# Softmax tail of the diagonal-dot kernel: last batch group's sums moved to accumulating fp32 matmuls, overflow test moved to ScalarE and GpSimd, exponentials kept in the result tile

A Trainium2 kernel in Tile, reviewed for correctness before it was run.

## The reference

~~~python
import numpy as np
def setup_inputs():
    B, N, D = 8, 4096, 512
    return {
        "x": np.random.randn(B, N, D).astype(np.float32),
        "y": np.random.randn(B, N, D).astype(np.float32),
    }
def reference(x, y):
    gram = np.matmul(x, y.transpose(0, 2, 1))
    diag = np.diagonal(gram, axis1=1, axis2=2)
    diag = diag - diag.max(axis=-1, keepdims=True)
    exp = np.exp(diag)
    return (exp / exp.sum(axis=-1, keepdims=True)).astype(np.float32)
import numpy as _np_drawn
_drawn = setup_inputs
def setup_inputs():
    _np_drawn.random.seed(257031952)
    return _drawn()
~~~

## The kernel before

This version passed the check below.

~~~python
from contextlib import ExitStack
import concourse.bass as bass
import concourse.tile as tile
from concourse import bass_utils, mybir
from concourse import bass_isa
from concourse._compat import with_exitstack
@with_exitstack
def kernel_body(
    ctx: ExitStack,
    tc: tile.TileContext,
    x: bass.AP,
    y: bass.AP,
    out: bass.AP,
):
    nc = tc.nc
    ctx.enter_context(tc.manual_schedule())
    f32 = mybir.dt.float32
    Alu = mybir.AluOpType
    Act = mybir.ActivationFunctionType
    X = mybir.AxisListType.X
    B, N, D = x.shape
    P = nc.NUM_PARTITIONS
    G = 32
    Q = P // G
    C = N // G
    R = 32
    K = 6
    W = 2
    F = 17
    V = 8
    L = 320
    TOP = 1e30
    S = B // Q * (C // R)
    xv = x.rearrange("(s b) (j c) d -> s (b j) c d", b=Q, j=G)
    yv = y.rearrange("(s b) (j c) d -> s (b j) c d", b=Q, j=G)
    ov = out.rearrange("(s b) (j c) -> s (b j) c", b=Q, j=G)
    big = ctx.enter_context(tc.tile_pool(name="big", bufs=1))
    small = ctx.enter_context(tc.tile_pool(name="small", bufs=1))
    xs = [big.tile([P, R * D + i], f32, name=f"xs{i}") for i in range(2)]
    ys = big.tile([P, R * D + 1], f32, name="ys")
    side = big.tile([P, K * D], f32, name="side")
    psum = ctx.enter_context(tc.tile_pool(name="psum", bufs=1, space=bass.MemoryType.PSUM))
    diag = [small.tile([P, C + i], f32, name=f"diag{i}") for i in range(B // Q)]
    res = [small.tile([P, C], f32, name=f"res{i}") for i in range(B // Q)]
    exp0 = small.tile([P, C], f32, name="exp0")
    parts = small.tile([P, 5], f32, name="parts")
    ones = small.tile([P, 1], f32, name="ones")
    nc.gpsimd.memset(ones, 1.0)
    def columns(t, r0, n):
        c0 = t % (C // R) * R + r0
        return slice(c0, c0 + n)
    def rows(tile_, r0, n):
        return tile_[:, r0 * D : (r0 + n) * D].rearrange("p (r d) -> p r d", d=D)
    def dots_of(t, r0, n):
        return diag[t * R // C][:, columns(t, r0, n)]
    def load(tile_, view, t, r0, n):
        nc.sync.dma_start(out=rows(tile_, r0, n), in_=view[t * R // C, :, columns(t, r0, n), :])
    def load_x(t, r0, n):
        load(xs[t % 2], xv, t, r0, n)
    def load_y(t, r0, n):
        load(ys, yv, t, r0, n)
    def products(t, r0, n, yt):
        xt = rows(xs[t % 2], r0, n)
        nc.vector.tensor_tensor(out=xt, in0=xt, in1=yt, op=Alu.mult)
    def sums(t, r0, n):
        nc.vector.tensor_reduce(out=dots_of(t, r0, n), in_=rows(xs[t % 2], r0, n), axis=X, op=Alu.add)
    def sums_act(t, r0, n):
        for r in range(r0, r0 + n):
            row = xs[t % 2][:, r * D : (r + 1) * D]
            nc.scalar.activation(out=row, in_=row, func=Act.Copy, accum_out=dots_of(t, r, 1))
    def dot(t, e0, n, got):
        xt = xs[t % 2][:, e0 : e0 + n]
        nc.vector.scalar_tensor_tensor(
            out=xt, in0=xt, scalar=1.0, in1=ys[:, e0 : e0 + n], op0=Alu.mult, op1=Alu.mult, accum_out=got
        )
    def over_quadrant(name, column, op, negate=False):
        got = small.tile([P, 1], f32, name=name)
        nc.vector.tensor_reduce(
            out=got, in_=column.to_broadcast([P, G]), axis=X, op=op, negate=negate, apply_transpose=True
        )
        return got
    def largest(out, d):
        nc.vector.tensor_reduce(out=out, in_=d, axis=X, op=Alu.max)
    def exps(i, d):
        mxp = small.tile([P, 1], f32, name=f"mxp{i}")
        largest(mxp, d)
        nmx = over_quadrant(f"nmx{i}", mxp, Alu.max, negate=True)
        sump = small.tile([P, 1], f32, name=f"sump{i}")
        nc.scalar.activation(out=res[i], in_=diag[i][:, :C], func=Act.Exp, bias=nmx, scale=1.0, accum_out=sump)
        return sump
    def normalize(i, sump):
        total = over_quadrant(f"sum{i}", sump, Alu.add)
        rc = small.tile([P, 1], f32, name=f"rc{i}")
        nc.vector.reciprocal(out=rc, in_=total)
        nc.vector.tensor_single_scalar(out=res[i], in_=res[i], scalar=rc, op=Alu.mult)
    nc.vector.addr_align(128, offset=0, max_nops=0)
    nc.scalar.addr_align(128, offset=0, max_nops=0)
    for _ in range(5):
        nc.sync.drain()
    for t in range(S - 2):
        if t == 0:
            load_x(t, 0, 2)
        load_x(t, 2 if t == 0 else 0, R - 2 if t == 0 else R)
        load_y(t, 0, R)
        nc.scalar.activation(out=side, in_=ys[:, (R - K) * D : R * D], func=Act.Copy)
        if t == C // R:
            normalize(0, sump)
        products(t, 0, R - K, rows(ys, 0, R - K))
        products(t, R - K, K, rows(side, 0, K))
        sums(t, 0, R - W)
        sums_act(t, R - W, W)
        if t == C // R - 1:
            sump = exps(0, diag[0])
    t = S - 2
    load_x(t, 0, R)
    for r0, n in ((0, F), (F, R - F)):
        load_y(t, r0, n)
        products(t, r0, n, rows(ys, r0, n))
    sums(t, R - V, V)
    sums_act(t, 0, R - V)
    t += 1
    H = C - R
    largest(diag[1][:, C:], diag[1][:, :H])
    nm0 = over_quadrant("nm0", diag[1][:, C:], Alu.max, negate=True)
    nc.vector.memset(ys[:, R * D : R * D + 1], 1.0)
    def exps_ahead(c0, c1, part):
        nc.scalar.activation(
            out=exp0[:, c0:c1], in_=diag[1][:, c0:c1], func=Act.Exp, bias=nm0, scale=1.0, accum_out=part
        )
    exps_ahead(0, H, parts[:, 0:1])
    x1, y1, done = 0, 0, 0
    for i, (n, m) in enumerate(((15, F), (8, 8), (5, 4), (2, 2))):
        for tile_, view, r0, k in ((xs[t % 2], xv, x1, n), (ys, yv, y1, m)):
            load(tile_, view, t, r0, k)
            if tile_ is ys:
                y1 += m
            else:
                x1 += n
            while done < min(x1, y1):
                dot(t, done * D, D, dots_of(t, done, 1))
                done += 1
        if i < 3:
            exps_ahead(H + x1 - n, H + x1, parts[:, i + 1 : i + 2])
    E = R * D
    cut = E - L
    tail = xv[t * R // C].rearrange("p c d -> p (c d)")
    o = columns(t, 0, R).start * D
    nc.sync.dma_start(out=xs[t % 2][:, x1 * D : cut], in_=tail[:, o + x1 * D : o + cut])
    load_y(t, y1, R - y1)
    nc.sync.dma_start(out=xs[t % 2][:, cut:E], in_=tail[:, o + cut : o + E])
    for p, n in ((0, G), (G, G), (2 * G, G), (3 * G, G)):
        nc.sync.dma_start(out=ov[0, p : p + n, :], in_=res[0][p : p + n, :])
    dot(t, (R - 2) * D, D, dots_of(t, R - 2, 1))
    exps_ahead(C - 4, C - 1, parts[:, 4:5])
    others = small.tile([P, 1], f32, name="others")
    nc.scalar.activation(out=parts, in_=parts, func=Act.Copy, accum_out=others)
    dot(t, (R - 1) * D, D - L, xs[t % 2][:, E:])
    dot(t, cut, L + 1, dots_of(t, R - 1, 1))
    exps_ahead(C - 1, C, None)
    mxp = small.tile([P, 1], f32, name="mxp")
    largest(mxp, diag[1][:, H:])
    sump = small.tile([P, 1], f32, name="sump")
    nc.vector.tensor_tensor(out=sump, in0=exp0[:, C - 1 :], in1=others, op=Alu.add)
    total = over_quadrant("total", sump, Alu.add)
    rc = small.tile([P, 1], f32, name="rc")
    nc.vector.reciprocal(out=rc, in_=total)
    nc.vector.tensor_single_scalar(out=res[1], in_=exp0, scalar=rc, op=Alu.mult)
    nc.scalar.dma_start(out=ov[1], in_=res[1])
    all_ = psum.tile([1, 1], f32, name="all_")
    nc.tensor.matmul(all_, lhsT=sump, rhs=ones, start=True, stop=True)
    fits = small.tile([1, 1], mybir.dt.int32, name="fits")
    nc.vector.tensor_single_scalar(out=fits, in_=all_, scalar=TOP, op=Alu.is_lt)
    nmx = over_quadrant("nmx", mxp, Alu.max, negate=True)
    sumx = small.tile([P, 1], f32, name="sumx")
    resx = small.tile([P, C], f32, name="resx")
    nc.scalar.activation(out=resx, in_=diag[1][:, :C], func=Act.Exp, bias=nmx, scale=1.0, accum_out=sumx)
    totalx = over_quadrant("totalx", sumx, Alu.add)
    rcx = small.tile([P, 1], f32, name="rcx")
    nc.vector.reciprocal(out=rcx, in_=totalx)
    nc.vector.tensor_single_scalar(out=resx, in_=resx, scalar=rcx, op=Alu.mult)
    fit = nc.values_load(fits, engines=(mybir.EngineType.SP,), min_val=0, max_val=1)
    with tc.If(fit == 0):
        nc.sync.dma_start(out=ov[1], in_=resx)
_INS = ['x', 'y']
_OUTS = [((8, 4096), 'float32')]
def kernel(**inputs):
    import numpy as _np
    import concourse.bacc as _bacc
    import concourse.tile as _tile
    from concourse import mybir as _mybir
    from concourse.bass_utils import run_bass_kernel_spmd as _run
    nc = _bacc.Bacc("TRN2", target_bir_lowering=False, num_devices=1)
    arrays, args = {}, []
    for name in _INS:
        a = _np.ascontiguousarray(inputs[name])
        if a.dtype.kind in "iu":
            a = a.astype(_np.int64)
        arrays[f"in_{name}_dram"] = a
        args.append(nc.dram_tensor(f"in_{name}_dram", a.shape, _mybir.dt.from_np(a.dtype), kind="ExternalInput").ap())
    for i, (shape, dtype) in enumerate(_OUTS):
        dt = _mybir.dt.from_np(_np.dtype(dtype))
        args.append(nc.dram_tensor(f"out_{i}_dram", shape, dt, kind="ExternalOutput").ap())
    with _tile.TileContext(nc) as tc:
        kernel_body(tc, *args)
    r = _run(nc, [arrays], core_ids=[0])
    got = tuple(r.results[0][f"out_{i}_dram"] for i in range(len(_OUTS)))
    return got[0]
~~~

## The change

The change shortens the chain after the last dot product. Partial exponential sums are multiplied early by a block-diagonal matrix of ones, `quads`, into a PSUM column `total`. Only the last column's contribution is then added by a second accumulating matmul, so VectorE goes straight to the reciprocal. The all-partition sum `every` is built the same way, and its comparison against `TOP` moves off VectorE. The exponentials are written directly to `res[1]` and scaled there, which frees the space of `exp0`.

~~~diff
--- before.py
+++ after.py
@@ -41,12 +41,22 @@
     side = big.tile([P, K * D], f32, name="side")
     psum = ctx.enter_context(tc.tile_pool(name="psum", bufs=1, space=bass.MemoryType.PSUM))
     diag = [small.tile([P, C + i], f32, name=f"diag{i}") for i in range(B // Q)]
     res = [small.tile([P, C], f32, name=f"res{i}") for i in range(B // Q)]
-    exp0 = small.tile([P, C], f32, name="exp0")
+    def column(name):
+        return small.tile([P, 1], f32, name=name)
     parts = small.tile([P, 5], f32, name="parts")
-    ones = small.tile([P, 1], f32, name="ones")
+    others = column("others")
+    ones = column("ones")
     nc.gpsimd.memset(ones, 1.0)
+    every = psum.tile([1, 1], f32, name="every")
+    whole = small.tile([1, 1], f32, name="whole")
+    fits = small.tile([1, 1], mybir.dt.int32, name="fits")
+    quads = small.tile([P, P], f32, name="quads")
+    nc.gpsimd.memset(quads, 0.0)
+    for q in range(Q):
+        nc.gpsimd.memset(quads[q * G : (q + 1) * G, q * G : (q + 1) * G], 1.0)
+    total = psum.tile([P, 1], f32, name="total")
     def columns(t, r0, n):
         c0 = t % (C // R) * R + r0
         return slice(c0, c0 + n)
     def rows(tile_, r0, n):
@@ -124,9 +134,9 @@
     nm0 = over_quadrant("nm0", diag[1][:, C:], Alu.max, negate=True)
     nc.vector.memset(ys[:, R * D : R * D + 1], 1.0)
     def exps_ahead(c0, c1, part):
         nc.scalar.activation(
-            out=exp0[:, c0:c1], in_=diag[1][:, c0:c1], func=Act.Exp, bias=nm0, scale=1.0, accum_out=part
+            out=res[1][:, c0:c1], in_=diag[1][:, c0:c1], func=Act.Exp, bias=nm0, scale=1.0, accum_out=part
         )
     exps_ahead(0, H, parts[:, 0:1])
     x1, y1, done = 0, 0, 0
     for i, (n, m) in enumerate(((15, F), (8, 8), (5, 4), (2, 2))):
@@ -151,32 +161,30 @@
     for p, n in ((0, G), (G, G), (2 * G, G), (3 * G, G)):
         nc.sync.dma_start(out=ov[0, p : p + n, :], in_=res[0][p : p + n, :])
     dot(t, (R - 2) * D, D, dots_of(t, R - 2, 1))
     exps_ahead(C - 4, C - 1, parts[:, 4:5])
-    others = small.tile([P, 1], f32, name="others")
     nc.scalar.activation(out=parts, in_=parts, func=Act.Copy, accum_out=others)
+    nc.tensor.matmul(total, lhsT=quads, rhs=others, start=True, stop=False)
+    nc.tensor.matmul(every, lhsT=others, rhs=ones, start=True, stop=False)
     dot(t, (R - 1) * D, D - L, xs[t % 2][:, E:])
     dot(t, cut, L + 1, dots_of(t, R - 1, 1))
     exps_ahead(C - 1, C, None)
-    mxp = small.tile([P, 1], f32, name="mxp")
+    mxp = column("mxp1")
     largest(mxp, diag[1][:, H:])
-    sump = small.tile([P, 1], f32, name="sump")
-    nc.vector.tensor_tensor(out=sump, in0=exp0[:, C - 1 :], in1=others, op=Alu.add)
-    total = over_quadrant("total", sump, Alu.add)
-    rc = small.tile([P, 1], f32, name="rc")
+    nc.tensor.matmul(total, lhsT=quads, rhs=res[1][:, C - 1 :], start=False, stop=True)
+    nc.tensor.matmul(every, lhsT=res[1][:, C - 1 :], rhs=ones, start=False, stop=True)
+    rc = column("rc1")
     nc.vector.reciprocal(out=rc, in_=total)
-    nc.vector.tensor_single_scalar(out=res[1], in_=exp0, scalar=rc, op=Alu.mult)
+    nc.vector.tensor_single_scalar(out=res[1], in_=res[1], scalar=rc, op=Alu.mult)
+    nc.scalar.activation(out=whole, in_=every, func=Act.Copy)
+    nc.gpsimd.tensor_single_scalar(out=fits, in_=whole, scalar=TOP, op=Alu.is_lt)
     nc.scalar.dma_start(out=ov[1], in_=res[1])
-    all_ = psum.tile([1, 1], f32, name="all_")
-    nc.tensor.matmul(all_, lhsT=sump, rhs=ones, start=True, stop=True)
-    fits = small.tile([1, 1], mybir.dt.int32, name="fits")
-    nc.vector.tensor_single_scalar(out=fits, in_=all_, scalar=TOP, op=Alu.is_lt)
-    nmx = over_quadrant("nmx", mxp, Alu.max, negate=True)
-    sumx = small.tile([P, 1], f32, name="sumx")
+    nmx = over_quadrant("nmx1", mxp, Alu.max, negate=True)
+    sumx = column("sumx")
     resx = small.tile([P, C], f32, name="resx")
     nc.scalar.activation(out=resx, in_=diag[1][:, :C], func=Act.Exp, bias=nmx, scale=1.0, accum_out=sumx)
     totalx = over_quadrant("totalx", sumx, Alu.add)
-    rcx = small.tile([P, 1], f32, name="rcx")
+    rcx = column("rcx")
     nc.vector.reciprocal(out=rcx, in_=totalx)
     nc.vector.tensor_single_scalar(out=resx, in_=resx, scalar=rcx, op=Alu.mult)
     fit = nc.values_load(fits, engines=(mybir.EngineType.SP,), min_val=0, max_val=1)
     with tc.If(fit == 0):
~~~

## The check

The check is the build for the chip, then a run in the instruction-level simulator with its race detector on. The run must end, and the outputs must be finite and agree with the reference within bounds. The ways it can end:

A. it passes
B. a data race: two accesses to the same memory (SBUF, PSUM or DRAM) that nothing orders, a PSUM bank conflict among them
C. a semaphore race: a wait that different increments can meet, or an increment or clear that is not ordered with a wait and can change what the wait sees
D. deadlock or hang: instructions wait on each other for ever, whether the build finds the cycle, the simulator stops, or the run times out
E. NaN or inf turns up in an output or on the way
F. wrong values: finite, but they differ from the reference by more than the check allows
G. a read of memory that was never written or still holds another tile's data, or an access out of bounds
H. the build refuses the kernel: no space, an operand or instruction that the hardware rules do not allow, or a check of the builder such as low-precision accumulation
I. the chip stops the program with an error

## The review, before the run

**PSUM groups (most suspect at first sight).** Two accumulation groups are open together: `total` start, `every` start, `total` stop, `every` stop. The Trainium skill's PSUM page says that a starting matmul clears the written-bits of its whole 2 KiB bank in the quadrants it writes. Sharing a bank would therefore lose the first `total` product. `every` and `total` are separate tiles with different names in a `bufs=1` pool, and PSUM tiles are padded to a bank. They take two of eight banks, so neither start clears the other. VectorE reading `total` while TensorE writes `every` is also not a bank conflict.

**Matrix shape and meaning.** `lhsT=quads` is [128,128] and `rhs=others` is [128,1], giving [128,1]. `quads` is symmetric with four 32×32 blocks of ones, so partition m receives the sum over its own quadrant, which is one batch (G=32). `every` uses [128,1] against [128,1], as the old `all_` did. All operands are fp32 and the weights are 0 or 1.

**Initialisation.** `quads` is zeroed whole, then blocks at partitions 0, 32, 64 and 96 are set, all on GpSimd. The block memsets overwrite what the whole one zeroed, and Tile tracks and orders these overlapping writes. `parts` has five columns: column 0 from `exps_ahead(0, H, ...)`, columns 1 to 3 from the loop (96–110, 111–118, 119–123), column 4 from 124–126. Column 127 enters through the second matmuls. No column is missed or counted twice.

**`res[1]` in place.** ScalarE writes every column, and TensorE reads `res[1][:, C - 1 :]` twice. VectorE then overwrites the tile with `tensor_single_scalar(out=res[1], in_=res[1], scalar=rc, ...)`. The reciprocal only waits for the `total` matmul. The later `every` matmul also reads that column, so the overwrite needs its own wait on TensorE. Tile tracks that write-after-read on the same tile, and `tc.manual_schedule()` fixes only the order. The output DMA follows the scaling, and nothing writes `res[1]` afterwards.

**Deadlock.**
- ScalarE runs the last exponential, then `whole` (waits for TensorE), then the output DMA (waits for VectorE), then `resx` (waits for `nmx1`).
- VectorE runs the last dots, `largest`, the reciprocal (waits for TensorE), the scaling, then `nmx1`.
- TensorE waits only for ScalarE and the early memsets. GpSimd waits for `whole`, and SP waits for `fits`.
- No cycle appears.

**Space.** The large tiles take 65536 + 65540 + 65540 + 12288 = 208904 bytes per partition, close to the roughly 208 KiB usable, so growth would matter. `exp0` (512 bytes) leaves and `quads` (512 bytes) enters. The tiles of one to five columns fall from 18 to 17. The total does not grow.

**Names.** `mxp1`, `rc1` and `nmx1` do not collide with the `0` versions. `normalize` has its own local `total`, and `over_quadrant` its own parameter `column`, so neither shadowing does harm.

**Engine rules.** GpSimd never touches PSUM: ScalarE first copies `every` into `whole`. The comparison has an immediate scalar, fp32 input and int32 output, as on VectorE before. Whether the builder accepts that form on GpSimd is a new operand rule, and it deserves the least trust.

**Numerics.** The dots have a standard deviation near 22.6. The last 1024 samples of a batch could exceed the first 3072's maximum by perhaps 20, and exp(20) is about 5e8. That is far below 1e30 and fp32 overflow, so no infinity meets a zero weight in `quads`. The fallback is not taken. On a chip an infinity would turn other batches' `total` into NaN, but `every` would fail the test and `resx` would replace the output.

**Output order.** The conditional store to `ov[1]` and the ScalarE store keep the arrangement that passed.

Chances: A 89%, B 2%, C 1%, D 1%, E 1%, F 2%, G 1%, H 3%, I 0%.

Forecast: A

## The result

The version passed the check. It also gave the right result on a Trainium2 chip.

## An earlier try

An earlier version of this change was refused by the build:

~~~text
ValueError: I-254 (InstTensorScalarPtr): ins[0], tensor 'all__85', is in PSUM, which the Pool engine (nc.gpsimd) cannot read or write, and the compiler refuses it. Issue this instruction on nc.vector or nc.scalar, or give it a tensor in SBUF
  line 209, in kernel: kernel_body(tc, *args)
  line 177, in kernel_body: nc.gpsimd.tensor_single_scalar(out=fits, in_=all_, scalar=TOP, op=Alu.is_lt)
~~~

From that version to this one:

~~~diff
--- before.py
+++ after.py
@@ -42,16 +42,20 @@
     psum = ctx.enter_context(tc.tile_pool(name="psum", bufs=1, space=bass.MemoryType.PSUM))
     diag = [small.tile([P, C + i], f32, name=f"diag{i}") for i in range(B // Q)]
     res = [small.tile([P, C], f32, name=f"res{i}") for i in range(B // Q)]
-    exp0 = small.tile([P, C], f32, name="exp0")
+    def column(name):
+        return small.tile([P, 1], f32, name=name)
     parts = small.tile([P, 5], f32, name="parts")
-    ones = small.tile([P, 1], f32, name="ones")
+    others = column("others")
+    ones = column("ones")
     nc.gpsimd.memset(ones, 1.0)
+    every = psum.tile([1, 1], f32, name="every")
+    whole = small.tile([1, 1], f32, name="whole")
+    fits = small.tile([1, 1], mybir.dt.int32, name="fits")
     quads = small.tile([P, P], f32, name="quads")
     nc.gpsimd.memset(quads, 0.0)
     for q in range(Q):
         nc.gpsimd.memset(quads[q * G : (q + 1) * G, q * G : (q + 1) * G], 1.0)
     total = psum.tile([P, 1], f32, name="total")
-    all_ = psum.tile([1, 1], f32, name="all_")
     def columns(t, r0, n):
         c0 = t % (C // R) * R + r0
         return slice(c0, c0 + n)
@@ -131,7 +135,7 @@
     nc.vector.memset(ys[:, R * D : R * D + 1], 1.0)
     def exps_ahead(c0, c1, part):
         nc.scalar.activation(
-            out=exp0[:, c0:c1], in_=diag[1][:, c0:c1], func=Act.Exp, bias=nm0, scale=1.0, accum_out=part
+            out=res[1][:, c0:c1], in_=diag[1][:, c0:c1], func=Act.Exp, bias=nm0, scale=1.0, accum_out=part
         )
     exps_ahead(0, H, parts[:, 0:1])
     x1, y1, done = 0, 0, 0
@@ -158,29 +162,28 @@
         nc.sync.dma_start(out=ov[0, p : p + n, :], in_=res[0][p : p + n, :])
     dot(t, (R - 2) * D, D, dots_of(t, R - 2, 1))
     exps_ahead(C - 4, C - 1, parts[:, 4:5])
-    others = small.tile([P, 1], f32, name="others")
     nc.scalar.activation(out=parts, in_=parts, func=Act.Copy, accum_out=others)
     nc.tensor.matmul(total, lhsT=quads, rhs=others, start=True, stop=False)
-    nc.tensor.matmul(all_, lhsT=others, rhs=ones, start=True, stop=False)
+    nc.tensor.matmul(every, lhsT=others, rhs=ones, start=True, stop=False)
     dot(t, (R - 1) * D, D - L, xs[t % 2][:, E:])
     dot(t, cut, L + 1, dots_of(t, R - 1, 1))
     exps_ahead(C - 1, C, None)
-    mxp = small.tile([P, 1], f32, name="mxp")
+    mxp = column("mxp1")
     largest(mxp, diag[1][:, H:])
-    nc.tensor.matmul(total, lhsT=quads, rhs=exp0[:, C - 1 :], start=False, stop=True)
-    nc.tensor.matmul(all_, lhsT=exp0[:, C - 1 :], rhs=ones, start=False, stop=True)
-    rc = small.tile([P, 1], f32, name="rc")
+    nc.tensor.matmul(total, lhsT=quads, rhs=res[1][:, C - 1 :], start=False, stop=True)
+    nc.tensor.matmul(every, lhsT=res[1][:, C - 1 :], rhs=ones, start=False, stop=True)
+    rc = column("rc1")
     nc.vector.reciprocal(out=rc, in_=total)
-    nc.vector.tensor_single_scalar(out=res[1], in_=exp0, scalar=rc, op=Alu.mult)
+    nc.vector.tensor_single_scalar(out=res[1], in_=res[1], scalar=rc, op=Alu.mult)
+    nc.scalar.activation(out=whole, in_=every, func=Act.Copy)
+    nc.gpsimd.tensor_single_scalar(out=fits, in_=whole, scalar=TOP, op=Alu.is_lt)
     nc.scalar.dma_start(out=ov[1], in_=res[1])
-    fits = small.tile([1, 1], mybir.dt.int32, name="fits")
-    nc.gpsimd.tensor_single_scalar(out=fits, in_=all_, scalar=TOP, op=Alu.is_lt)
-    nmx = over_quadrant("nmx", mxp, Alu.max, negate=True)
-    sumx = small.tile([P, 1], f32, name="sumx")
+    nmx = over_quadrant("nmx1", mxp, Alu.max, negate=True)
+    sumx = column("sumx")
     resx = small.tile([P, C], f32, name="resx")
     nc.scalar.activation(out=resx, in_=diag[1][:, :C], func=Act.Exp, bias=nmx, scale=1.0, accum_out=sumx)
     totalx = over_quadrant("totalx", sumx, Alu.add)
-    rcx = small.tile([P, 1], f32, name="rcx")
+    rcx = column("rcx")
     nc.vector.reciprocal(out=rcx, in_=totalx)
     nc.vector.tensor_single_scalar(out=resx, in_=resx, scalar=rcx, op=Alu.mult)
     fit = nc.values_load(fits, engines=(mybir.EngineType.SP,), min_val=0, max_val=1)
~~~

## Why

The build, the simulator with its race detector, and a chip run all passed. The earlier try isolates one place. The rest follows from the code.

**Engine for the test.** The earlier try had `nc.gpsimd.tensor_single_scalar(out=fits, in_=all_, ...)`. The build refused it: `ins[0], tensor 'all__85', is in PSUM, which the Pool engine (nc.gpsimd) cannot read or write`. The passing version inserts `nc.scalar.activation(out=whole, in_=every, func=Act.Copy)` and gives GpSimd the SBUF copy. That this build succeeds also settles that `is_lt` with fp32 input and int32 output is accepted on GpSimd.

**Two open accumulation groups.** TensorE issues `total` start, `every` start, `total` stop, `every` stop. The Trainium skill's page "PSUM — Partial Sum Buffer" says a starting matmul clears the written-bits of its whole bank in the quadrants it writes. `every` and `total` are separate PSUM tiles and PSUM tiles are padded to a bank, so the `every` start leaves the bits of `total` alone.

With both as columns of one tile, the `every` start (one output partition, hence quadrant 0) would clear the bits for partitions 0 to 31. On a chip the second `total` matmul would then overwrite there, so batch 4 would be divided by the exponentials of column 127 alone: finite, wrong values. Not run.

**Position of the second matmuls.** They read `res[1][:, C - 1 :]` and stand after `exps_ahead(C - 1, C, None)`, the first write of that column. Placed before it, they would read a column never written, which the simulator fills with NaN. Not run.

**Scaling in place.** The reciprocal needs only the `total` matmul, while the following `every` matmul also reads `res[1][:, C - 1 :]`. VectorE then overwrites the tile with `tensor_single_scalar(out=res[1], in_=res[1], scalar=rc, op=Alu.mult)`. That write-after-read needs its own wait on TensorE. The kernel contains no explicit semaphore call, so Tile must supply it, and the race detector reported nothing.

Values alone would be weak evidence here. A scaled column would change only `every`, which feeds only the comparison with `TOP`.

**Sums.** `parts` receives columns 0–95, 96–110, 111–118, 119–123 and 124–126 of `diag[1]`. Column 127 enters through the second matmuls. The four 32×32 blocks of `quads` add up each batch over its own 32 partitions.

**Space.** The four large tiles take 208904 bytes per partition. `exp0` leaves and `quads` enters, 512 bytes each, and the tiles of one to five columns drop from 18 to 17. The earlier try held both `exp0` and `quads`. It was refused for the PSUM operand, so it does not show whether both would have fitted.

**Not settled.** With dots of standard deviation near 22.6, a sum of 1e30 is not expected, so the `fit == 0` store probably did not happen. No output says so. `resx` is computed as a full softmax, so taking that branch would also give a right output.

## On a chip

The chip run gave the right result. If the fallback store did not happen, that covers the accumulation into `total` and the scaled values of `res[1]` for these inputs. It does not show that `every` was right or that the scaling waited for the last matmul, since neither reaches the output. The fallback after an overflow, where an infinity meets the zero weights of `quads`, rests on the code alone (not run). Leftover written-bits from an earlier kernel do not matter by the Trainium skill's page "PSUM — Partial Sum Buffer", since each group begins with `start=True`.

## The review in hindsight

The forecast was right. The deciding step was the first paragraph: it wrote down the interleaved order of the two groups and then checked that the two tiles occupy different banks. The paragraph on engine rules was the other important one. It noticed that GpSimd gets `whole` and not `every`, which is exactly the point on which the earlier try was refused.

One step was thinly supported. The review says Tile tracks the write-after-read on `res[1]` and that `tc.manual_schedule()` "fixes only the order", without saying where that comes from. Better support was at hand: the version before the change passed under the same call with no explicit semaphore in its code, so the waits had to be generated.

The review called the fp32-to-int32 comparison on GpSimd its least trusted place. That doubt was reasonable, and the successful build closed it.

## What to carry to other kernels

When work moves from VectorE to GpSimd, check the memory space of every operand: a PSUM operand is refused at build, and a copy through ScalarE or VectorE into SBUF is needed first. When two matmul accumulation groups are open at once, write out their start and stop order and confirm that they lie in different banks, or at least different quadrants. When a tile becomes both source and result of an in-place step, list every earlier reader of it on other engines, including those whose output the in-place step does not itself need.
